# A change to a kernel

A Trainium2 kernel in raw Bass. Each change is traced through the code before it is run; then its result is given, and at the end why.

## The inputs

From the reference program:

~~~python
D_MODEL = 1024
BATCH = 1
SEQ = 128
DEPTH = 2
DEC_BATCH = 1
DEC_SEQ = 256
PAST_LEN = 128
GRID_W = 64
N_HEADS = 8
N_KV_HEADS = 4
HEAD_DIM = 64
KV_GROUP = N_HEADS // N_KV_HEADS
ROPE_THETA = 10000.0
Q_BLOCK = 128
ATTN_Q_W = N_HEADS * HEAD_DIM
ATTN_KV_W = N_KV_HEADS * HEAD_DIM
GMLP_GROUPS = 4
GMLP_CHUNK = 128
GMLP_GROUP_W = 128
GMLP_W = GMLP_GROUPS * GMLP_GROUP_W
DN_HEADS = 4
DN_DK = 128
DN_DV = 128
DN_W = DN_HEADS * DN_DV
DN_CHUNK = 64
CONV_K = 5
N_DIR = 2
N_BRANCH = 3
BRANCH_W = 512
IN_SIZES = (ATTN_Q_W, ATTN_KV_W, ATTN_KV_W, GMLP_W, GMLP_W, 3 * DN_W, N_DIR * DN_HEADS, N_DIR * DN_HEADS, DN_W, N_BRANCH * D_MODEL)
IN_W = sum(IN_SIZES)
FFN_DIM = 2816
N_EXPERTS = 8
TOP_K = 2
EXPERT_DIM = 1408
N_MOD = 6
EPS = 1e-6
kernel_name = 'hybrid_diffusion_prefix_trunk_step'
~~~

The reference program's inputs, by name, type and shape:

~~~text
x_prompt: float32 [1, 128, 1024]
x_sample: float32 [1, 256, 1024]
cache_attn_k: float32 [1, 2, 128, 4, 64]
cache_attn_v: float32 [1, 2, 128, 4, 64]
state_delta: float32 [1, 2, 2, 4, 128, 128]
c: float32 [1, 1024]
c_ctx: float32 [1024]
ada_w: float32 [2, 1024, 6144]
ada_b: float32 [2, 6144]
norms: float32 [2, 4, 1024]
w_in: float32 [2, 1024, 7184]
qk_norm: float32 [2, 2, 64]
gmlp_norm: float32 [2, 512]
gmlp_ws: float32 [2, 4, 128, 128]
gmlp_bs: float32 [2, 4, 128]
dn_conv: float32 [2, 5, 1536]
dn_a_log: float32 [2, 2, 4]
dn_dt_bias: float32 [2, 2, 4]
dn_norm: float32 [2, 128]
w_branch: float32 [2, 3, 512, 1024]
w_out: float32 [2, 1024, 1024]
ffn_w_gate: float32 [1, 1024, 2816]
ffn_w_up: float32 [1, 1024, 2816]
ffn_w_down: float32 [1, 2816, 1024]
moe_router: float32 [1, 1024, 8]
moe_w_gate: float32 [1, 8, 1024, 1408]
moe_w_up: float32 [1, 8, 1024, 1408]
moe_w_down: float32 [1, 8, 1408, 1024]
~~~

## The kernel

This version passes the check below. Parts that the changes do not touch are left out, as marked.

~~~python
import math
from contextlib import ExitStack
import numpy as np
import concourse.bass as bass
from concourse import mybir
F32 = mybir.dt.float32
F32R = mybir.dt.float32r
BF16 = mybir.dt.bfloat16
U32 = mybir.dt.uint32
I32 = mybir.dt.int32
ALU = mybir.AluOpType
ACT = mybir.ActivationFunctionType
AX = mybir.AxisListType
P = 128
D = 1024
KT = D // P
DEPTH = 2
CTX, LAT = 128, 256
TOK = CTX + LAT
NT = TOK // P
# ... lines 21 to 26 left out
NE, ED = 8, 1408
EPS = 1e-6
TOP_K, SLOTS = 2, P
SIDE, REST = 64, 6
VISITS = ((0, None), (1, 0), (None, 1), (2, 2), (None, 3), (3, None))
N_SIDE = 1 + max(s for _, s in VISITS if s is not None)
N_FIX = NE - sum(item is None for item, _ in VISITS)
FIRST = 1 + max(item for item, _ in VISITS if item is not None)
MAX_ITEMS = N_FIX + REST
NI = MAX_ITEMS + 1 + N_SIDE * SIDE // SLOTS
SIDE0 = (MAX_ITEMS + 1) * SLOTS
BY_RANK = ((0, None), (1, 0), (2, 2), (3, None), (4, None), (5, None), (None, 3), (None, 1))
def expert_at(item, side):
    return item if item is not None else MAX_ITEMS + 1 + side // 2
def rank_tables():
    at = [expert_at(item, side) for item, side in BY_RANK]
    first = [SLOTS * item - 1 if item is not None else SIDE0 + SIDE * side - 1 for item, side in BY_RANK]
# ... lines 44 to 49 left out
NSLOT = 4
SLOT = 4096
CROW = CTX + LAT + 4 * (CONV_K // 2)
COUT = CROW - (CONV_K - 1)
LAT0 = CTX + 4
SEG = ((0, 0, CTX), (1, CTX, TOK))
T_QKV, T_BA, T_A, T_BT, T_UV, T_G, T_Z = 0, 12, 13, 19, 20, 26, 50
# ... lines 57 to 125 left out
def build(nc, cst_d, x_prompt, x_sample, cache_k, cache_v, state_in, c, c_ctx, ada_w, ada_b, norms, w_in, qk_norm,
# ... lines 127 to 129 left out
    with ctx:
        def sb(name, n, dt=F32):
            return ctx.enter_context(nc.sbuf_tensor(name, [P, n], dt))
        def sem(name):
            return ctx.enter_context(nc.semaphore(name))
# ... lines 135 to 141 left out
        ring = sb_at("ring", NSLOT * SLOT)
        H = sb_at("hT", KT * TOK)
        GT = sb_at("gates", 24 * TOK)
        CV = sb_at("conv", 12 * COUT)
        KK_ = sb("ktok", NT * 512)
        OT = sb_at("oT", 12 * TOK)
        RX = sb_at("work", 10240)
# ... lines 149 to 153 left out
        def v3(ap, a):
            return ap.rearrange("p (a b) -> p a b", a=a)
        hT, xt = v3(H[:, :], KT), v3(RX[:, 0:NT * D], NT)
        steps = [CV[:, 0:D]] * NT, [H[:, D * t:D * (t + 1)] for t in range(NT)]
        junk = RX[:, 5120:6144]
        gain_rows = v3(RX[:, 3072:5120], 2), v3(OT[:, 2304:4352], 2)
# ... lines 160 to 166 left out
        ident, inclL, inclU, same, ones = (cst[:, i * P:(i + 1) * P] for i in range(5))
        rope = cst[:, 640:768].rearrange("p (t f a q) -> p t f a q", t=2, f=2, a=2)
        chsel = cst[:, 768:770]
        eps1, eps128, one1 = (cst[:, 770 + i:771 + i] for i in range(3))
# ... lines 171 to 182 left out
        mod = modv[:, :].rearrange("p (l a k s) -> p l a k s", l=DEPTH, a=6, k=KT)
# ... lines 184 to 210 left out
        def lane_bank(b, x, half=0):
# ... lines 212 to 257 left out
        def kk(n):
            m_off[1] += n
            assert m_off[1] <= NT * 512
            return KK_[:, m_off[1] - n:m_off[1]]
        xslots, yslots = (nc.dram_tensor(n, (NI * SLOTS, D), F32, kind="Internal").ap() for n in ("xslots", "yslots"))
# ... lines 263 to 265 left out
        ytok, xs = gt(D), gt(D)
        side_y = gt(512)
        esel = v3(gt(NT * SLOTS), NT)
        route = gt(NROUTE)
        tri, slot1 = route[:, 0:P], route[:, P:2 * P]
        before, item = v3(route[:, 2 * P:2 * P + NE * NE], NE), route[:, 2 * P + NE * NE:2 * P + NE * NE + NI]
        by_rank = v3(route[:, 2 * P + NE * NE + NI:NROUTE], 4)
        sel2 = tuple(kk(NT * NE).rearrange("p (t e) -> p t e", t=NT) for _ in range(2))
        rank = v3(kk(NT * NE), NT)
        cnt, nit, e_lo, e_hi = (kk(NE) for _ in range(4))
        tri8 = v3(kk(NE * NE), NE)
        own, own2, own3 = (v3(kk(NI * NE), NI) for _ in range(3))
        key, nrank, over, to_rest = (kk(NE) for _ in range(4))
        given = v3(kk(NE * 4), NE)
        looked = kk(NE * 4 * NE).rearrange("p (e a r) -> p e a r", e=NE, a=4)
        past = v3(kk(NT * NE), NT)
        it_e, it_lo = kk(NI), kk(NI)
        picks = tuple(v3(kk(NT * NE), NT) for _ in range(2))
        place2 = v3(kk(NT * 2), NT)
        row_of = kk(NT * 2).bitcast(U32)
        lrow = kk(TOK)
        w_upper = upper("w_upper_a", "work", 6144, SLOT), upper("w_upper_b", "conv", 0, SLOT)
        otS = upper("oT_split", "oT", 0, SLOT)
        side_x = v3(H[:, 0:2 * SIDE * KT], KT)
        side_ht = [v3(H[:, 1024 + SIDE * FE * a:1024 + SIDE * FE * (a + 1)], FE) for a in range(2)]
        side_xs = RX[:, 3072:3072 + D]
# ... lines 292 to 299 stand in the diff
        def small(n):
            off[0] += n
            assert off[0] <= SMALL
            return sm[:, off[0] - n:off[0]]
        ba = v3(small(48), NT)
        beta, gg, t1, t2, beg, edec, eg = (v3(small(24), NT) for _ in range(7))
        gcs = v3(small(24), NT)
        table = small(NI + 2).bitcast(I32)
# ... lines 308 to 312 left out
        vss, oss = small(3), small(12)
        xss, yss = small(3), small(3)
        m8, i8, i8f = (stats[:, 24 * i:24 * (i + 1)] for i in range(3))
        oh0, oh1, comb = (v3(small(24), NT) for _ in range(3))
        scP = small(KT * (ADA_M + ADA_W - 2)).rearrange("p (k m) -> p k m", k=KT)
        baw = OT[:, 4224:4352]
        baT = KK_[0:16, 1024:1024 + TOK]
# ... lines 320 to 322 left out
        banks = ctx.enter_context(nc.psum_tensor("bank", [P, 8 * 512], F32))
        B = [banks[:, 512 * i:512 * (i + 1)] for i in range(8)]
        def two(b, w):
            return banks[:, 512 * b:512 * (b + 2)].rearrange("p (b n) -> p b n", b=2)[:, :, 0:w]
        s_slot = [sem(f"slot{i}_full") for i in range(NSLOT)]
        S = {n: sem(n) for n in PER}
        (cst_in, mask_in, rows_in, x_in, bf_ok, rt_mm, rt_ev, side_out, sc_ok, ada_mm, ada_ev, ada_t, ada_cp, mod_ok, lw_in, cache_in, parked,
         unparked, kv_out, st_out, st_in, y_out, gu_g, gu_u, gu_s, gu_f, gu_hi, gu_h, w_hi, w_lo, down_mm, rl_mm, rl_e, ht_mm, ht_ev, route_in,
         ots_full, mw_hi, mv_lo, th_mm, hh_ok, hl_ok, ga_lo, mg_mm, msg_ok, mh_ok, ga_mm, ga_ev, dn_mm, yt_ok,
         route_ok, s_zero, zero_out, rows0, rows1, rows2, xs_in, ys_out, y_a, y_s, xo_ev, sp_turn, act_step, dve_step, pool_step) = (sem(n) for n in (
            "cst_in mask_in rows_in x_in bf_ok rt_mm rt_ev side_out sc_ok ada_mm ada_ev ada_t ada_cp mod_ok lw_in cache_in parked "
            "unparked kv_out st_out st_in y_out gu_g gu_u gu_s gu_f gu_hi gu_h w_hi w_lo down_mm rl_mm rl_e ht_mm ht_ev route_in "
            "ots_full mw_hi mv_lo th_mm hh_ok hl_ok ga_lo mg_mm msg_ok mh_ok ga_mm ga_ev dn_mm yt_ok "
            "route_ok s_zero zero_out rows0 rows1 rows2 xs_in ys_out y_a y_s xo_ev sp_turn act_step dve_step pool_step").split())
        H_BANK = (0, 1, 3, 4, 5, 7)
        moved = (rows0, rows1, rows2)
# ... lines 339 to 344 stand in the diff
        gate_order, turns = [], []
        for v, (item_v, side_v) in enumerate(VISITS):
            if item_v is not None:
                if side_v is not None:
                    both = [(side_v + a, b) for a, b in ((0, 0), (0, 1), (1, 0), (0, 2), (1, 1), (1, 2))]
# ... lines 350 to 382 left out
        def wait(eng, name, layer, n):
            if PER[name] * layer + n > 0:
                eng.wait_ge(S[name], PER[name] * layer + n)
        def linker(eng, step):
            n = [0]
            def link(ins):
                n[0] += 1
                ins.then_inc(step, 1)
                eng.wait_ge(step, n[0])
# ... lines 392 to 404 left out
        M_GU, M_DN, M_SLOT = 6, 4, 5
# ... lines 406 to 468 left out
        FF_LOOP = 4
# ... lines 470 to 529 left out
        def parts_to(j, first=0):
            return sum(len(M_PART[x]) for x in range(first, j))
        G_IT, D_IT, M_IT = parts_to(M_GU), parts_to(M_GU + M_DN, M_GU), parts_to(M_GU + M_DN)
# ... lines 533 to 580 left out
        def _(sp):
# ... lines 582 to 584 left out
            sp.dma_start(xt[:, 0], x_prompt[0]).then_inc(x_in, 16)
            sp.dma_start(xt[:, 1:3], x_sample[0].rearrange("(t p) n -> p t n", p=P)).then_inc(x_in, 16)
            for u, (kind, *at) in enumerate(order):
                if u == 1:
                    sp.wait_ge(rows_in, 96)
                if kind == "w" and at[1] == 4:
                    wait(sp, "xt_p", at[0], KT)
                    sp.dma_start(xpark.rearrange("p (t n) -> p t n", t=NT), xt).then_inc(parked, 16)
# ... lines 593 to 599 left out
                if kind == "w" and at[1] == 9:
                    sp.wait_ge(s_zero, at[0] + 1)
                    sp.dma_start((xslots, yslots)[at[0]].rearrange("(i p) n -> p i n", p=P),
                                 RX[:, 6144:7168].unsqueeze(1).to_broadcast([P, NI, D])).then_inc(zero_out, 16)
# ... lines 604 to 608 left out
                elif kind == "w":
# ... lines 610 to 612 left out
                    elif i < 18:
                        n0 = 256 * (i - 14)
                        src = w_branch[layer, :, :, n0:n0 + 256].rearrange("b (k p) n -> p (b k) n", p=P)
# ... lines 616 to 629 left out
            def moe_load(e, j, v):
# ... lines 631 to 634 left out
                if j < M_GU:
                    n0 = 512 * (j // 2)
                    for g, w in enumerate((moe_g, moe_u)):
                        src = w[0, ex, r, n0:n0 + n].rearrange("a (k p) n -> p (a k) n", p=P)
                        sp.dma_start(d[:, :, g], src).then_inc(m_sem(j, v), 16)
                else:
                    src = moe_d[0, ex, r, :].rearrange("a (k p) n -> p (a k) n", p=P)
                    sp.dma_start(d.rearrange("p k g n -> p k (g n)"), src).then_inc(m_sem(j, v), 16)
# ... lines 643 to 645 left out
            def store_out(i):
                for half in range(2):
                    sp.wait_ge(yt_ok, 2 * i + half + 1)
                    sp.dma_start(slot_rows(yslots, i)[:, 512 * half:512 * (half + 1)], ytok[:, 512 * half:512 * (half + 1)]).then_inc(ys_out, 16)
            def side_load(s):
                sp.dma_start(side_xs, slot_rows(xslots, MAX_ITEMS + 1 + s // 2)).then_inc(xs_in, 16)
# ... lines 652 to 678 left out
            sp.wait_ge(route_ok, 5)
            n_items = sp.value_load(table[0:1, NI:NI + 1], min_val=N_FIX, max_val=MAX_ITEMS)
            last_item = sp.value_load(table[0:1, NI + 1:NI + 2], min_val=N_FIX - 1, max_val=MAX_ITEMS - 1)
            expert_of = {}
            for v, j in loads[M_GU + M_DN:]:
# ... lines 684 to 686 left out
                if v not in expert_of:
                    x = expert_at(item, s)
                    expert_of[v] = sp.value_load(table[0:1, x:x + 1], min_val=0, max_val=NE - 1)
# ... lines 690 to 692 left out
                if j == M_SLOT and item is not None:
                    store_out(item - 1)
                    rows_load(v)
            with sp.Fori(FIRST, n_items) as i:
                e = sp.value_load(table[0:1, bass.ds(i, 1)], min_val=0, max_val=NE - 1)
                for j in range(M_GU + M_DN):
                    if j < M_SLOT:
                        m_used(sp, j + M_SLOT, m_last(j + M_SLOT), i - 1)
                    else:
                        m_used(sp, j - M_SLOT, m_last(j - M_SLOT), i)
                    sp.sem_inc(sp_turn, 1)
                    moe_load(e, j, None)
                    if j == M_SLOT:
# ... lines 706 to 712 stand in the diff
                sp.dma_start(dst, yrow[0][:, t]).then_inc(y_out, 16)
            sp.wait_ge(y_out, 16 * NT)
        @block.gpsimd
        def _(pool):
            link = linker(pool, pool_step)
            def bc(ap, n):
                return ap.unsqueeze(2).to_broadcast([ap.shape[0], ap.shape[1], n])
            st = v3(RX[:, 8192:8704], 4)
# ... lines 721 to 728 left out
            pool.dma_start(RX[:, 6144:6144 + NMASK], cst_d[:, NRES:NRES + NMASK]).then_inc(mask_in, 16)
            for layer in range(DEPTH):
                wait(pool, "xk", layer, 0)
                if layer == 0:
                    first = at_ring("w", 0, 0)
                    pool.wait_ge(s_slot[slot(first)], full(first))
                for dst, src in ((v3(baw, KT), w_in[layer, :, C_BA:C_BA + 16].rearrange("(k p) n -> p k n", p=P)),
                                 (ggain, gmlp_norm[layer].partition_broadcast(P)),
                                 (qkgain, qk_norm[layer].rearrange("a d -> (a d)").partition_broadcast(P)),
# ... lines 738 to 740 left out
                    pool.dma_start(dst, src).then_inc(lw_in, 16)
# ... lines 742 to 801 left out
                pool.dma_start(xt, xpark.rearrange("p (t n) -> p t n", t=NT)).then_inc(unparked, 16)
            wait(pool, "br_ev", 1, 8)
            pool.dma_start(route, cst_d[:, NRES + NMASK:NCST]).then_inc(route_in, 16)
            def row_at(t, j):
                return bass.IndirectOffsetOnAxis(row_of[:, 2 * t + j:2 * t + j + 1], axis=0)
            pool.wait_ge(zero_out, 16 * DEPTH)
            pool.wait_ge(ht_ev, 2 * NT)
            pool.wait_ge(route_ok, 6)
            for t in range(NT):
                for j in range(TOP_K):
                    pool.indirect_dma_start(xslots, row_at(t, j), h2tok[:, t], None).then_inc(moved[t], 16)
            n_items = pool.value_load(table[0:1, NI:NI + 1], min_val=N_FIX, max_val=MAX_ITEMS)
            for done in moved:
                pool.wait_ge(done, 32)
            for s in range(N_SIDE):
                pool.wait_ge(side_yt, FG + s + 1)
                if s:
                    pool.wait_ge(side_out, 32 * s)
                r0 = SIDE0 + SIDE * s
# ... lines 821 to 827 stand in the diff
                    pool.indirect_dma_start(yrow[j][:, t], None, yslots, row_at(t, j)).then_inc(moved[t], 16)
            pool.wait_ge(unparked, 16 * DEPTH)
            pool.wait_ge(kv_out, 32 * DEPTH)
            pool.wait_ge(st_out, 32 * DEPTH)
        @block.tensor
        def _(pe):
            mm = nc.tensor.matmul
            def tr(out, in_):
                return nc.tensor.transpose(out, in_, ident)
# ... lines 837 to 840 left out
            st = v3(RX[:, 8192:8704], 4)
            for i in range(4):
                tr(B[0][:, i * P:(i + 1) * P], st[:, i]).then_inc(rt_mm, 1)
# ... lines 844 to 877 left out
            def gain_row(layer, a, g, half, b):
                for k in range(4):
                    last = mm(B[b][:, k * P:(k + 1) * P], mod[:, layer, a, 4 * half + k, g:g + 1].to_broadcast([P, P]), ident,
                              start=True, stop=True)
                last.then_inc(S["gr_mm"], 1)
# ... lines 883 to 898 left out
            def token_tiles(layer, n, i, between=None):
                for g in range(2):
# ... lines 901 to 908 left out
                    for t in range(NT):
# ... lines 910 to 916 left out
                        ts = slice(t * P, (t + 1) * P)
# ... lines 918 to 927 left out
            for layer in range(DEPTH):
# ... lines 929 to 1004 left out
                for half in range(2):
                    wait(pe, "kvt_ev", layer, 4 + half)
                    for a in range(2):
                        for n in range(2):
                            src = (kcache if n else qkv[:, 0, 512:768]) if half == 0 else qkv[:, 1 + n, 512:768]
# ... lines 1010 to 1241 left out
                for t in range(NT):
                    if t == NT - 1:
                        pe.wait_ge(ada_cp, set_end(at["wo"]))
                    for half in range(2):
                        out, ts, low = y_of(t)[:, 512 * half:512 * (half + 1)], slice(t * P, (t + 1) * P), raw_unit(layer, 18 + half, True)
# ... lines 1247 to 1279 left out
                def gate_up(j, it=None):
                    first = 2 * j + (2 * FF_LOOP * it if it is not None else 0)
# ... lines 1282 to 1293 left out
                if layer == 0:
# ... lines 1295 to 1305 left out
                    for u in range(FF_DN):
# ... lines 1307 to 1311 left out
                        for t in range(NT):
                            if u == 0 and t == NT - 1:
                                pe.wait_ge(gu_h, FG)
                            ts = slice(t * P, (t + 1) * P)
# ... lines 1316 to 1325 left out
                else:
# ... lines 1327 to 1423 left out
                    def main_visit(i, v=None):
                        for j in range(M_GU):
                            if j < 2:
                                pe.wait_ge(ga_lo, 2 * i + j + 1)
                            if j == 0 and v is None:
                                pe.wait_ge(side_yt, FG + N_SIDE)
# ... lines 1430 to 1486 left out
                                side_slot(v + 1, 9)
                            elif pair_next(v):
                                side_slot(after(v), 1)
                    for v, (item_v, side_v) in enumerate(VISITS):
                        if item_v is not None and side_v is not None:
# ... lines 1492 to 1507 stand in the diff
            link = linker(act, act_step)
            def copy(out, in_):
                return go(out, in_, ACT.Copy)
            act.wait_ge(rt_ev, 5)
            go(scP[:, :, ADA_W - 2:ADA_W], rows[:, 160:176].rearrange("p (s k) -> p k s", s=2), ACT.Silu).then_inc(sc_ok, 1)
            def y_root(layer, idx, t):
                wait(act, "y_mm", layer, NT * idx + t + 1)
                link(go(junk, y_of(t), ACT.Square, accum_out=yss[:, t:t + 1]))
                go(yss[:, t:t + 1], yss[:, t:t + 1], ACT.Sqrt, bias=eps1, scale=1.0 / D).then_inc(S["y_rt"], 1)
            def x_root(layer, idx, t):
                if layer or idx:
                    wait(act, "xk", layer, t + 1 if idx else t + 1 - NT)
                link(go(junk, xt[:, t], ACT.Square, accum_out=xss[:, t:t + 1]))
                go(xss[:, t:t + 1], xss[:, t:t + 1], ACT.Sqrt, bias=eps1, scale=1.0 / D).then_inc(S["x_rt"], 1)
            def row_copies(layer, idx, qs, bank):
                for q in qs:
                    wait(act, "gr_mm", layer, 4 * idx + q + 1)
                    copy(gain_rows[idx][:, q // 2, 512 * (q % 2):512 * (q % 2 + 1)], B[bank[q]][:, :]).then_inc(S["gr_ev"], 1)
            def h_upper(layer, idx, split=True, between=None):
                act.wait_ge(mod_ok, 4 * layer + 2 * idx + 1)
                for k in range(0, KT, 2):
# ... lines 1529 to 1531 left out
                    for s, lo, hi in SEG:
                        last = go(hT[:, k, lo:hi], B[T_BANK[k % 4]][:, lo:hi], ACT.Identity, bias=mod[:, layer, 3 * idx, k, s:s + 1],
                                  scale=mod[:, layer, 3 * idx + 1, k, s:s + 1])
                    last.then_inc(S["h_a"], 1)
                    if split:
                        for i, made in enumerate(("h_a", "h_d")):
                            wait(act, made, layer, 4 * idx + k // 2 + 1)
                            copy(hT_hi[:, k + i], hT[:, k + i]).then_inc(S["h_hi"], 1)
            def upper_w(layer, i, m):
# ... lines 1541 to 1551 left out
                copy(upper_block(layer, i, m), wblock(layer, i, m)).then_inc(S["w_up"], 1)
            def ff_upper(j, it=None, only=slice(0, 2)):
# ... lines 1554 to 1556 left out
                for raw, hi, _ in ff_parts(j)[only]:
                    copy(hi, raw).then_inc(w_hi, 1)
            def ada_copy(units, b, buf):
                act.wait_ge(ada_mm, units[-1] + 1)
                copy(buf[:, 0:512], B[b][:, :]).then_inc(ada_ev, 1)
            for layer in range(DEPTH):
                at = ADA_AT[layer]
                def evac(n, out, func=ACT.Copy, width=512):
                    wait(act, "proj_mm", layer, n + 1)
                    src = B[token_bank(n)] if T_A <= n < T_G or n >= T_Z else feature_bank(n)
                    go(out, src[:, 0:width], func).then_inc(S["proj_ev"], 1)
# ... lines 1568 to 1582 left out
                copy(ba_hi, v3(baw, KT)).then_inc(S["w_up"], 1)
                wait(act, "pads", layer, 1)
                for j in range(12):
                    wait(act, "proj_mm", layer, j + 1)
                    copy(pre[:, j, 2:2 + CTX], feature_bank(j)[:, 0:CTX])
                    copy(pre[:, j, CTX + 6:CTX + 6 + LAT], feature_bank(j)[:, CTX:TOK]).then_inc(S["proj_ev"], 1)
# ... lines 1589 to 1592 left out
                copy(baT, feature_bank(T_BA)[0:16, 0:TOK]).then_inc(S["proj_ev"], 1)
# ... lines 1594 to 1596 left out
                for t in range(NT):
                    wait(act, "proj_mm", layer, T_A + t + 1)
                    for a in range(2):
                        src = B[token_bank(T_A + t)][:, 256 * a:256 * a + 256].rearrange("p (b c d) -> p b c d", b=2, c=2)
                        dst = qkv[:, t, 256 * a:256 * a + 256].rearrange("p (c b d) -> p b c d", b=2, c=2)
# ... lines 1602 to 1607 left out
                    go(CV[:, 4 * t * COUT:4 * (t + 1) * COUT], CV[:, 4 * t * COUT:4 * (t + 1) * COUT], ACT.Silu).then_inc(S["silu"], 1)
                wait(act, "silu", layer, 3)
                go(GT[:, 12 * CROW:12 * CROW + 8 * COUT], CV[:, 0:8 * COUT], ACT.Square).then_inc(S["dsq"], 1)
                for m in range(2):
                    upper_w(layer, 5, m)
                wait(act, "dst", layer, 1)
                go(dsq[:, 0], B[2][:, 0:COUT], ACT.Sqrt, bias=eps128, scale=float(DK))
                go(dsq[:, 1], B[3][:, 0:COUT], ACT.Sqrt, bias=eps1).then_inc(S["droot"], 1)
# ... lines 1616 to 1618 left out
                copy(ba, v3(B[0][:, 0:48], NT)).then_inc(S["proj_ev"], 1)
# ... lines 1620 to 1622 left out
                go(asq, qkv[:, :, 0:768], ACT.Square).then_inc(S["a_sq"], 1)
# ... lines 1624 to 1650 left out
                for i in range(6):
                    wait(act, "kvt_mm", layer, i + 1)
                    dst = vtok[:, i] if i < 3 else ktok[:, i - 3]
# ... lines 1654 to 1666 left out
                for i in range(n_at + 4):
                    if i < n_at:
# ... lines 1669 to 1675 left out
                        for b in range(2):
                            h = 8 * t + 4 * (j // 2) + 2 * b + j % 2
                            last = go(Pb[:, i % 2, b, 0:w], B[2 + 2 * (i % 2) + b][:, 0:w], ACT.Exp, bias=anm[:, 2 * i + b:2 * i + b + 1],
                                      accum_out=ars[:, h:h + 1])
# ... lines 1680 to 1809 left out
                else:
                    h_upper(layer, 1, False)
                    act.wait_ge(ht_mm, 2 * NT)
                    for n in range(2 * NT):
                        copy(h2tok[:, n // 2, 512 * (n % 2):512 * (n % 2 + 1)], B[H_BANK[n]][:, :]).then_inc(ht_ev, 1)
                    act.wait_ge(route_ok, 2)
                    go(m8[:, 1::8], m8[:, 1::8], ACT.Exp).then_inc(rl_e, 1)
                    go(vss, vss, ACT.Copy).then_inc(ys_out, 1)
                    def gathered(i):
                        for half in range(2):
                            act.wait_ge(ga_mm, 2 * i + half + 1)
                            copy(xg_hi[:, 4 * half:4 * half + 4], v3(B[4 + half][:, :], 4)).then_inc(ga_ev, 1)
                    def hidden_upper(b, i):
                        act.wait_ge(th_mm, M_BLK * i + b + 1)
                        n = b_width(b) // P
                        copy(ehid_hi[:, 4 * b:4 * b + n], v3(B[TURN_BANK[b]][:, 0:n * P], n)).then_inc(hh_ok, 1)
# ... lines 1826 to 1833 left out
                    def out_half(half, i):
                        act.wait_ge(dn_mm, D_IT * i + D_IT)
                        copy(ytok[:, 512 * half:512 * (half + 1)], B[OUT_BANK[half]][:, :]).then_inc(yt_ok, 1)
                    def side_rows(s):
                        act.wait_ge(side_t, turned("rows", s))
                        copy(side_x[:, 0:4], v3(B[ROWS_AT[0]][:, :], 4))
                        copy(side_x[:, 4:8], v3(B[ROWS_AT[1]][:, :], 4)).then_inc(side_u, 1)
# ... lines 1841 to 1852 left out
                    def side_outs(s):
                        act.wait_ge(side_mm, side_done(s, M_GU + M_DN - 1))
                        if s > 1:
                            act.wait_ge(side_out, 32 * (s - 1))
                        copy(side_y[s % 2], B[SIDE_DOWN[s % 2]][:, :]).then_inc(side_yt, 1)
                    def pair_upper(i, v):
# ... lines 1859 to 1898 left out
                        act.wait_ge(ys_out, 32 * i + 1)
                        ahead_of(9)
                        for half in range(2):
                            out_half(half, i)
                    def item_upper(i, last, v=None):
# ... lines 1904 to 1920 left out
                                ahead(j, h, i)
                        if n_side is not None:
                            side_rows(n_side)
                        act.wait_ge(ys_out, 32 * i + 1)
                        if not last:
# ... lines 1926 to 1933 stand in the diff
                    gathered(0)
                    for v, (item_v, side_v) in enumerate(VISITS):
                        if item_v is not None and side_v is not None:
# ... lines 1937 to 1965 stand in the diff
            link = linker(dve, dve_step)
            def note(ins, name, layer, n):
                ins.then_inc(S[name], 1)
                wait(dve, name, layer, n)
            def note1(ins, signal):
# ... lines 1971 to 1975 left out
            for i, (lo, n) in enumerate(((0, 64), (64, 96), (160, 24), (184, 120))):
# ... lines 1977 to 1979 left out
            def ada_take(units, b):
# ... lines 1981 to 1983 left out
                dst = mod[:, layer].rearrange("p a k s -> p (a k) s")[:, 4 * i0:4 * (i0 + n_u)].rearrange("p (u m) s -> p u m s", u=n_u)
                bias = adab[:, layer, 4 * i0:4 * (i0 + n_u)].rearrange("p (u m) -> p u m", u=n_u).unsqueeze(3).to_broadcast([P, n_u, 4, 2])
                v.tensor_tensor(dst, B[b][:, 0:8 * n_u].rearrange("p (m u s) -> p u m s", m=4, u=n_u), bias, ALU.add).then_inc(ada_cp, 1)
                for i in [i0 + u for u in range(n_u) if i0 + u in ADA_DONE]:
# ... lines 1988 to 1992 left out
                    v.tensor_tensor(m, m, bc(nrmT[:, layer, g], 2), ALU.mult).then_inc(mod_ok, 1)
            def add_step(layer, idx, t):
                wait(dve, "y_rt", layer, NT * idx + t + 1)
                link(v.reciprocal(yss[:, t:t + 1], yss[:, t:t + 1]))
                link(v.scalar_tensor_tensor(steps[idx][t], y_of(t), yss[:, t:t + 1], gain_rows[idx][:, 0 if t == 0 else 1], ALU.mult, ALU.mult))
                v.tensor_tensor(xt[:, t], xt[:, t], steps[idx][t], ALU.add).then_inc(S["xk"], 1)
            def x_diag(layer, idx, t):
                wait(dve, "x_rt", layer, NT * idx + t + 1)
                link(v.reciprocal(xss[:, t:t + 1], xss[:, t:t + 1]))
                v.tensor_scalar(diag[:, t], ident, xss[:, t:t + 1], None, ALU.mult).then_inc(S["x_dg"], 1)
            def h_lower(layer, idx, split=True, between=None):
# ... lines 2004 to 2006 left out
                dve.wait_ge(mod_ok, 4 * layer + 2 * idx + 1)
# ... lines 2008 to 2021 left out
            for layer in range(DEPTH):
# ... lines 2023 to 2027 left out
                if layer == 0:
# ... lines 2029 to 2032 left out
                    v.tensor_copy(lmask[:, :], RX[:, 6144:6144 + NMASK]).then_inc(bf_ok, 1)
# ... lines 2034 to 2062 left out
                for j in range(8):
                    wait(dve, "dst", layer, j + 2)
# ... lines 2065 to 2071 left out
                v.tensor_reduce(ass, asq.rearrange("p t (h d) -> p (t h) d", d=HD), AX.X, ALU.add).then_inc(S["a_ss"], 1)
# ... lines 2073 to 2299 left out
                if layer == 0:
# ... lines 2301 to 2311 left out
                    wait(dve, "gr_ev", layer, 8)
# ... lines 2313 to 2319 left out
                else:
                    h_lower(layer, 1, False)
                    ada_take(at["nb"], 7)
                    dve.wait_ge(rl_mm, 1)
                    v.tensor_copy(lrow[0:NE], B[6][0:NE, 0:TOK]).then_inc(route_ok, 1)
                    dve.wait_ge(rl_mm, 2)
# ... lines 2326 to 2332 left out
                    v.tensor_tensor(m8[:, 1::8], m8[:, 1::8], m8[:, 0::8], ALU.subtract).then_inc(route_ok, 1)
# ... lines 2334 to 2339 left out
                    v.tensor_tensor(sel, *picks, ALU.add).then_inc(route_ok, 1)
                    dve.wait_ge(rl_mm, 3)
                    dve.wait_ge(route_ok, 3)
                    link(v.tensor_tensor(rank, v3(B[6][:, 32:56], NT), sel, ALU.mult))
                    v.tensor_tensor(esel, slot1.unsqueeze(1).to_broadcast([P, NT, SLOTS]), bc(rank[:, :, 0], SLOTS),
                                    ALU.is_equal).then_inc(route_ok, 1)
                    link(v.tensor_copy(cnt, B[6][:, 56:64]))
                    def choose_items():
# ... lines 2348 to 2373 left out
                        v.tensor_scalar(table[:, NI + 1:NI + 2], e_hi[:, NE - 1:NE], 1.0, None, ALU.subtract).then_inc(route_ok, 1)
                    def place_rows():
# ... lines 2376 to 2382 left out
                        at, first, room, jump, rest = (x.unsqueeze(1).to_broadcast([P, NT, NE])
# ... lines 2384 to 2396 left out
                        v.tensor_copy(row_of, place2.rearrange("p t j -> p (t j)")).then_inc(route_ok, 1)
# ... lines 2398 to 2420 left out
                    def hidden_gate(b, i):
                        n = b_width(b)
                        dve.wait_ge(msg_ok, M_BLK * i + b + 1)
                        v.tensor_tensor(ehid[:, 0:n], B[GU_BANK[b][1]][:, 0:n], esg[:, 0:n], ALU.mult).then_inc(mh_ok, 1)
                    def half_lower(j, h, i, s=None):
# ... lines 2426 to 2431 stand in the diff
                            if b:
                                hidden_lower(b - 1, i)
                            half_lower(2 * b + 3, 0, i)
                            hidden_gate(b, i)
                            half_lower(2 * b + 3, 1, i)
# ... lines 2437 to 2442 left out
                        n_item, n_side = following(v_) if v_ is not None else (i + 1, None)
# ... lines 2444 to 2449 left out
                    def pair_lower(i, v_):
                        a, c = VISITS[v_][1], VISITS[v_ + 1][1]
# ... lines 2452 to 2470 left out
                        n_item, n_side = following(v_)
# ... lines 2472 to 2480 left out
                    lower(1, 0)
                    choose_items()
                    place_rows()
                    for v_, (item_v, side_v) in enumerate(VISITS):
                        if item_v is not None and side_v is not None:
# ... lines 2486 to 2512 stand in the diff
_OUTS = [(1, CTX, D), (1, LAT, D), (1, DEPTH, CTX, KVH, HD), (1, DEPTH, CTX, KVH, HD), (1, DEPTH, 2, DNH, DK, DK)]
def kernel(**inputs):
    import concourse.bacc as _bacc
    from concourse.bass_utils import run_bass_kernel_spmd as _run
    nc = _bacc.Bacc("TRN2", target_bir_lowering=False, num_devices=1)
    arrays = {"constants": constants()}
    args = [nc.dram_tensor("constants", (P, NCST), F32, kind="ExternalInput").ap()]
    for name in _INS:
        a = np.ascontiguousarray(inputs[name])
        arrays[f"in_{name}"] = a
        args.append(nc.dram_tensor(f"in_{name}", a.shape, mybir.dt.from_np(a.dtype), kind="ExternalInput").ap())
    args.append(nc.dram_tensor("xpark", (P, KT * TOK), F32, kind="Internal").ap())
    for i, shape in enumerate(_OUTS):
        args.append(nc.dram_tensor(f"out_{i}", shape, F32, kind="ExternalOutput").ap())
# ... lines 2527 to 2529 left out
~~~

## The check

Each version is built for the chip and then run in the instruction-level simulator with its race detector on. The run must end, and the outputs must be finite and agree with the reference within bounds. A version can fail by a data race, a semaphore race, a deadlock, NaN or inf, wrong values, a read of memory that it has not written, or a refusal by the build. The simulator fills memory that was never written with NaN and refuses most reads of bytes that still belong to an earlier tile.

## Change 1, to the kernel above

~~~diff
--- before.py
+++ after.py
@@ -292,8 +292,12 @@
         side_h, side_sg = ([RX[:, 4096 + 512 * i + 256 * a:4096 + 512 * i + 256 * (a + 1)] for a in range(2)] for i in range(2))
         side_y = side_y, RX[:, 5120:5632]
         h2tok = v3(H[:, :], NT)
-        yrow = h2tok, v3(ring[:, 0:NT * D], NT)
-        grow, gjunk = v3(ring[:, SLOT:SLOT + 2 * D], 2), ring[:, 2 * SLOT:2 * SLOT + D]
+        yrow = h2tok, v3(RX[:, 3072:3072 + NT * D], NT)
+        gjunk = ring[:, 2 * SLOT:2 * SLOT + D]
+        grow = (KK_[:, 0:512], KK_[:, 1024:1536]), (OT[:, 4096:4608], CV[:, 4096:4608])
+        gain_dram = nc.dram_tensor("gain_rows", (2, D), F32, kind="Internal").ap()
+        last_at = kk(NT * 2)
+        last_sel = H[:, 2432:2432 + NT * SLOTS], H[:, 2816:2816 + SLOTS]
         def set_end(units):
             return ADA_SET[units[-1]] + 1
         off = [0]
@@ -339,6 +343,10 @@
         Y_BANK, T_BANK, ROW_BANK = (4, 6, 0), (2, 3, 4, 5), (6, 7, 4, 5)
         def y_of(t):
             return banks[:, 512 * Y_BANK[t]:512 * Y_BANK[t] + D]
+        LAST_BANK = (0, 1), (4, 5), (2, 7)
+        def last_bank(t):
+            a, b = LAST_BANK[t]
+            return banks[:, :].rearrange("p (b n) -> p b n", b=8)[:, a:b + 1:b - a]
         GU_BANK, TURN_BANK, OUT_BANK = ((0, 1), (6, 7), (0, 1)), (2, 3, 2), (3, 6)
         SIDE_BANK, SIDE_DOWN, ROWS_AT = (4, 5), (7, 1), (0, 2)
         side_mm, side_s, side_g, side_t, side_u, side_yt = gu_g, gu_s, gu_f, gu_u, gu_h, gu_hi
@@ -706,7 +714,6 @@
                         store_out(i - 1)
                         sp.wait_ge(ga_mm, 2 * i + 2)
                         sp.dma_start(xs, slot_rows(xslots, i + 1)).then_inc(xs_in, 16)
-            store_out(last_item)
             for t in range(NT):
                 sp.wait_ge(xo_ev, t + 1)
                 dst = y_prompt[0] if t == 0 else y_sample[0, (t - 1) * P:t * P, :]
@@ -821,7 +828,16 @@
                 for x in range(2):
                     pool.dma_start(yslots[r0:r0 + SIDE, 512 * x:512 * (x + 1)], side_y[s % 2][CH[x]]).then_inc(side_out, 16)
             pool.wait_ge(side_out, 32 * N_SIDE)
-            pool.wait_ge(ys_out, 32 * n_items + 1)
+            pool.wait_ge(mod_ok, 4 * DEPTH)
+            for g in range(2):
+                dst = gain_dram[g].rearrange("(k p) -> p k", p=P)
+                pool.dma_start(dst, mod[:, DEPTH - 1, 5, :, g], allow_slow_non_contiguous=True).then_inc(side_out, 16)
+            pool.wait_ge(side_out, 32 * N_SIDE + 32)
+            for g in range(2):
+                for half in range(2):
+                    src = gain_dram[g, 512 * half:512 * (half + 1)]
+                    pool.dma_start(grow[g][half], src.partition_broadcast(P)).then_inc(side_out, 16)
+            pool.wait_ge(ys_out, 32 * n_items - 31)
             link(nc.gpsimd.tensor_tensor(place2, place2, place2, ALU.subtract))
             for t in range(NT):
                 for j in range(TOP_K):
@@ -1492,16 +1508,33 @@
                             pair_visit(item_v, v)
                         elif item_v is not None:
                             main_visit(item_v, v)
-                    pe.wait_ge(route_ok, 5)
+                    pe.wait_ge(route_ok, 7)
+                    for t in range(NT):
+                        last = tr(B[7][:, t * P:(t + 1) * P], last_sel[0][:, t * P:(t + 1) * P])
+                    last.then_inc(rl_mm, 1)
                     n_items = pe.value_load(table[0:1, NI:NI + 1], min_val=N_FIX, max_val=MAX_ITEMS)
                     with pe.Fori(FIRST, n_items) as i:
                         main_visit(i)
                 if at["n4"]:
                     wait(pe, "xk", layer, NT + 2)
                     ada_quads(at["n4"], 7)
-            pe.wait_ge(mod_ok, 4 * DEPTH)
-            for q, b in enumerate((0, 1, 5, 7)):
-                gain_row(DEPTH - 1, 5, q // 2, q % 2, b)
+            def gathered_rows(t, half):
+                mm(B[LAST_BANK[t][half]][:, :], ident, yrow[0][:, t, 512 * half:512 * (half + 1)], start=True, stop=False)
+            def last_rows(t, half):
+                return mm(B[LAST_BANK[t][half]][:, :], esel[:, t], ytok[:, 512 * half:512 * (half + 1)], start=t == 0, stop=True)
+            pe.wait_ge(y_s, NT)
+            gathered_rows(2, 0)
+            pe.wait_ge(y_a, NT + 1)
+            pe.wait_ge(y_s, NT + 1)
+            last_rows(0, 0)
+            last_rows(0, 1).then_inc(S["gr_mm"], 1)
+            gathered_rows(1, 0)
+            gathered_rows(1, 1)
+            last_rows(1, 0)
+            last_rows(1, 1).then_inc(S["gr_mm"], 1)
+            gathered_rows(2, 1)
+            last_rows(2, 0)
+            last_rows(2, 1).then_inc(S["gr_mm"], 1)
         @block.scalar
         def _(act):
             go = nc.scalar.activation
@@ -1926,8 +1959,12 @@
                             for j in (M_GU + 2, M_GU + 3):
                                 for h in parts_of(j + 2 - M_GU - M_DN):
                                     ahead(j, h, i)
-                        for half in range(2):
-                            out_half(half, i)
+                        if not last:
+                            for half in range(2):
+                                out_half(half, i)
+                    def scaled(t):
+                        act.wait_ge(moved[t], 64)
+                        go(yrow[0][:, t], yrow[0][:, t], ACT.Copy, scale=m8[:, 8 * t:8 * t + 1]).then_inc(y_a, 1)
                     for j in range(2):
                         for h in parts_of(j):
                             m_upper(act, j, h, 0)
@@ -1937,29 +1974,27 @@
                             pair_upper(item_v, v)
                         elif item_v is not None:
                             item_upper(item_v, False, v)
-                    act.wait_ge(route_ok, 5)
+                    act.wait_ge(rl_mm, 4)
+                    copy(esel, v3(B[7][:, 0:NT * SLOTS], NT))
                     last_item = act.value_load(table[0:1, NI + 1:NI + 2], min_val=N_FIX - 1, max_val=MAX_ITEMS - 1)
                     with act.Fori(FIRST, last_item) as i:
                         item_upper(i, False)
                     item_upper(last_item, True)
+                    for t in range(NT):
+                        scaled(t)
+                    link(go(vss, vss, ACT.Sqrt, bias=eps1, scale=0.0))
+                    act.wait_ge(dn_mm, D_IT * last_item + D_IT)
+                    copy(ytok[:, 0:512], B[OUT_BANK[0]][:, :]).then_inc(y_a, 1)
                     break
-            link(go(vss, vss, ACT.Sqrt, bias=eps1, scale=0.0))
-            for q, b in enumerate((0, 1, 5, 7)):
-                wait(act, "gr_mm", DEPTH - 1, 4 + q + 1)
-                copy(grow[:, q // 2, 512 * (q % 2):512 * (q % 2 + 1)], B[b][:, :]).then_inc(S["gr_ev"], 1)
-            def scaled(t):
-                act.wait_ge(moved[t], 64)
-                go(yrow[0][:, t], yrow[0][:, t], ACT.Copy, scale=m8[:, 8 * t:8 * t + 1]).then_inc(y_a, 1)
             def sum_root(t):
-                act.wait_ge(y_s, t + 1)
-                link(go(gjunk, yrow[0][:, t], ACT.Square, accum_out=vss[:, t:t + 1]))
+                if t == 0:
+                    act.wait_ge(y_s, NT + 2)
+                else:
+                    wait(act, "gr_mm", DEPTH - 1, 4 + t + 1)
+                link(go(v3(gjunk, 2), v3(yrow[0][:, 0], 2) if t == 0 else last_bank(t), ACT.Square, accum_out=vss[:, t:t + 1]))
                 go(vss[:, t:t + 1], vss[:, t:t + 1], ACT.Sqrt, bias=eps1, scale=1.0 / D).then_inc(S["y_rt"], 1)
-            scaled(0)
-            scaled(1)
-            sum_root(0)
-            scaled(2)
-            sum_root(1)
-            sum_root(2)
+            for t in range(NT):
+                sum_root(t)
         @block.vector
         def _(dve):
             v = nc.vector
@@ -2426,6 +2461,18 @@
                         if s is not None and h == 0:
                             dve.wait_ge(side_mm, side_done(s, j))
                         m_lower(dve, v, j, h, i, mv_lo)
+                    def select_last():
+                        link(v.tensor_scalar(own[:, 0, 0:1], e_hi[:, NE - 1:NE], -float(SLOTS), float(SLOTS + 1), ALU.mult, ALU.add))
+                        link(v.tensor_scalar(last_at, place2.rearrange("p t j -> p (t j)"), own[:, 0, 0:1], None, ALU.add))
+                        first, second = last_sel
+                        for t in range(NT):
+                            ts = first[:, t * P:(t + 1) * P]
+                            v.tensor_scalar(ts, slot1, last_at[:, 2 * t:2 * t + 1], m8[:, 8 * t:8 * t + 1], ALU.is_equal, ALU.mult)
+                            link(v.tensor_scalar(second, slot1, last_at[:, 2 * t + 1:2 * t + 2], m8[:, 8 * t + 1:8 * t + 2], ALU.is_equal, ALU.mult))
+                            last = v.tensor_tensor(ts, ts, second, ALU.add)
+                            if t < NT - 1:
+                                link(last)
+                        last.then_inc(route_ok, 1)
                     def item_lower(i, last, v_=None):
                         for b in range(M_BLK - 1):
                             lower(2 * b + 2, i)
@@ -2486,27 +2533,33 @@
                             pair_lower(item_v, v_)
                         elif item_v is not None:
                             item_lower(item_v, False, v_)
+                        if v_ == 1:
+                            select_last()
                     last_item = dve.value_load(table[0:1, NI + 1:NI + 2], min_val=N_FIX - 1, max_val=MAX_ITEMS - 1)
                     with dve.Fori(FIRST, last_item) as i:
                         item_lower(i, False)
                     item_lower(last_item, True)
+                    for t in range(NT):
+                        dve.wait_ge(y_a, t + 1)
+                        v.scalar_tensor_tensor(yrow[0][:, t], yrow[1][:, t], m8[:, 8 * t + 1:8 * t + 2], yrow[0][:, t],
+                                               ALU.mult, ALU.add).then_inc(y_s, 1)
+                    dve.wait_ge(dn_mm, D_IT * last_item + D_IT)
+                    v.tensor_copy(ytok[:, 512:], B[OUT_BANK[1]][:, :]).then_inc(y_s, 1)
                     break
-            def y_sum(t):
-                dve.wait_ge(y_a, t + 1)
-                v.scalar_tensor_tensor(yrow[0][:, t], yrow[1][:, t], m8[:, 8 * t + 1:8 * t + 2], yrow[0][:, t],
-                                       ALU.mult, ALU.add).then_inc(y_s, 1)
-            def y_add(t):
+            wait(dve, "gr_mm", DEPTH - 1, 5)
+            v.tensor_tensor(v3(yrow[0][:, 0], 2), v3(yrow[0][:, 0], 2), last_bank(0), ALU.add).then_inc(y_s, 1)
+            dve.wait_ge(y_s, NT + 2)
+            dve.wait_ge(side_out, 32 * N_SIDE + 96)
+            for t in range(NT):
+                if t:
+                    wait(dve, "gr_mm", DEPTH - 1, 4 + t + 1)
+                src = v3(yrow[0][:, 0], 2) if t == 0 else last_bank(t)
+                for half in range(2):
+                    last = v.tensor_tensor(yrow[1][:, t, 512 * half:512 * (half + 1)], src[:, half], grow[min(t, 1)][half], ALU.mult)
+                link(last)
                 wait(dve, "y_rt", DEPTH - 1, NT + t + 1)
-                wait(dve, "gr_ev", DEPTH - 1, 8)
                 link(v.reciprocal(vss[:, t:t + 1], vss[:, t:t + 1]))
-                link(v.scalar_tensor_tensor(yrow[0][:, t], yrow[0][:, t], vss[:, t:t + 1], grow[:, 0 if t == 0 else 1], ALU.mult, ALU.mult))
-                v.tensor_tensor(yrow[0][:, t], yrow[0][:, t], xt[:, t], ALU.add).then_inc(xo_ev, 1)
-            y_sum(0)
-            y_sum(1)
-            y_add(0)
-            y_sum(2)
-            y_add(1)
-            y_add(2)
+                v.scalar_tensor_tensor(yrow[0][:, t], yrow[1][:, t], vss[:, t:t + 1], xt[:, t], ALU.mult, ALU.add).then_inc(xo_ev, 1)
 _INS = ["x_prompt", "x_sample", "cache_attn_k", "cache_attn_v", "state_delta", "c", "c_ctx", "ada_w", "ada_b", "norms", "w_in",
         "qk_norm", "gmlp_norm", "gmlp_ws", "gmlp_bs", "dn_conv", "dn_a_log", "dn_dt_bias", "dn_norm", "w_branch", "w_out",
         "ffn_w_gate", "ffn_w_up", "ffn_w_down", "moe_router", "moe_w_gate", "moe_w_up", "moe_w_down"]
~~~

### Trace

1. The hunks, in order.
- Layout: `yrow[1]` moves from `ring` to `RX[:, 3072:6144]`. `grow` becomes slices of `KK_`, `OT`, `CV`. New are `gain_dram`, `last_at` (6 words from `kk`) and `last_sel` in `H[2432:2944]`.
- `LAST_BANK` is (0,1), (4,5), (2,7), with `last_bank(t)` a two-bank view.
- SP: `store_out(last_item)` is removed.
- Pool: gain rows travel through `gain_dram` on `side_out`; the `ys_out` wait becomes `32 * n_items - 31`.
- PE: waits `route_ok` 7, transposes `last_sel[0]` into `B[7]`, increments `rl_mm`; the tail matmuls replace `gain_row`.
- ACT: `out_half` is skipped on the last item; `B[7]` is copied to `esel`; `scaled`, the `ytok` half-0 copy and `sum_root` are reordered.
- DVE: `select_last` is new, after visit 1; the tail is rewritten.

2. Semaphore counts.
- `route_ok`: the passing code reaches 6 with the `row_of` copy, `select_last` adds 7, and PE waits for 7.
- `rl_mm`: DVE waits up to 3 in the old code, the transposes give 4, ACT waits for 4.
- `ys_out`: 1 from the `vss` copy plus 32 per stored item. With `n_items - 1` stores the total is 32·n_items − 31, which equals the new wait.
- `side_out`: N_SIDE = 4 gives 128, two DMAs give 160, four more give 224. DVE waits 128 + 96 = 224. Each wait is for a full total.
- `y_a`: 1 to 3 from `scaled`, 4 from the `ytok` copy. `y_s`: 1 to 3 from the sums, 4 from the `ytok` copy, 5 from the add for tile 0.
- `gr_mm`: the old tail raised it from 4 to 8 in the last layer, the new tail from 4 to 7. The waits are 5, 6 and 7, and all can be met.

3. Do the `grow` slices overwrite live data? `KK_` holds `sel2`, `rank`, `own` and `row_of`. N_FIX = 8 − 2 = 6, MAX_ITEMS = 12, NI = 13 + 2 = 15.
- Offsets: `sel2` 48, `rank` 24 (72), four vectors 32 (104), `tri8` 64 (168), `own`×3 360 (528), 32 more (560), `given` 32 (592), `looked` 256 (848), `past` 24 (872), `it_e`/`it_lo` 30 (902), `picks` 48 (950), `place2` 950:956, `row_of` 956:962, `lrow` 962:1346, `last_at` 1346:1352. This assumes no `kk` call in the lines left out.
- 1352 ≤ 1536, so the assert holds. `place2` and `row_of` lie in the gap 512:1024 and survive.
- `e_hi`, `own[:, 0, 0:1]` and `last_at` are overwritten. Their last use is `select_last`, on DVE after visit 1. The grow DMAs follow `side_out` 128, which needs `side_yt` of side 3, visit 4. Those matmuls need DVE lower work issued after `select_last`, so a chain exists.
- `OT[4096:4608]` and `CV[4096:4608]` start just past `otS` and `w_upper_b`, each of size SLOT. `OT` has 12·384 = 4608 words. COUT = 392 − 4 = 388 with CONV_K 5, so `CV` has 4656. Both slices are in bounds.

4. Does `yrow[1]` collide in `RX`? It covers `side_xs` (3072:4096), `side_h`/`side_sg` (4096:5120), `side_y[1]` (5120:5632) and `junk`. The gathers come after `pool.wait_ge(side_out, 32 * N_SIDE)`, when all side work has been stored. `w_upper_a` starts at 6144 and `xt` ends at 3072, so neither overlaps.

5. Are the gathers still clear of the last item? They now run while it computes. Its rows in `yslots` were never stored, but the `zero_out` DMA of layer 1 zeroed `yslots`, and Pool waits `zero_out` 32, so they read zero. The target `h2tok` is `H`; `last_sel[0]` there was read by transposes that precede the `Fori` loop. FIRST = 4 and `n_items` ≥ 6, so items 4 and 5 at least run after them, and the `ys_out` wait covers the store of item 4.

6. `last_sel` against side buffers. `side_ht` ends at 1024 + 64·FE·2; with FE = 1408/128 = 11 that is 2432, exactly the start of `last_sel`. `second` starts at 2432 + 384 = 2816 and ends at 2944 ≤ 3072. Inside `select_last`, the write of `ts` has no link of its own, but the next instruction's `link` wait follows it on the same engine. The index is place + 1 − 128·(n_items − 1), matched against `slot1`.

7. `B[7]` at the transposes. It is `GU_BANK[1][1]` and `SIDE_DOWN[0]`. PE writes it after visit 5, item 3. The down matmuls of item 3 need `hidden_gate` to have read it, so the old readers are finished. The next PE write is block 1 of item 4. ACT copies `esel` before `item_upper(4)`; the waits that hold that matmul behind later ACT work are in lines left out. The copy itself carries no increment, so its order to PE rests on later ACT increments.

8. Tail banks against the last down output. OUT_BANK is (3, 6); the tail uses 0, 1, 2, 4, 5, 7. `gathered_rows(2, 0)` writes `B[2]`, a TURN_BANK, after the last down matmuls, which depend on its readers. Its `start=True` group stays open while other banks take `first_mm`; the zero region is one bank, so the group survives. `last_rows` reads `ytok` after `y_a` 4 and `y_s` 4. Tile 0 uses `start=True` on banks 0 and 1, and DVE adds the result with one PSUM input.

9. Readers of `last_bank(t)` for t = 1, 2. ACT runs `wait(act, "gr_mm", DEPTH - 1, 4 + t + 1)` and then `go(v3(gjunk, 2), ... last_bank(t), ACT.Square, accum_out=...)`. DVE runs the same `wait(dve, "gr_mm", DEPTH - 1, 4 + t + 1)` and then `v.tensor_tensor(yrow[1][:, t, ...], src[:, half], grow[...], ALU.mult)` with `src = last_bank(t)`. Is one ordered after the other?
- t = 1, banks 4 and 5: DVE waits `y_rt` NT + 2 only after `link(last)`, that is after its PSUM reads. Before them it has seen `y_rt` NT + 1, from `sum_root(0)`.
- ACT goes from `sum_root(0)` straight to the Square of tile 1; its last wait on DVE was `y_s` 5, which precedes those reads.
- So after `sum_root(0)` ACT reads 1024 columns of banks 4 and 5, while DVE does a reciprocal, one 1024-wide op, and then reads bank 4. Nothing orders them, and the times are close.
- t = 2, banks 2 and 7: DVE has seen only `y_rt` NT + 2, and ACT's Square of tile 2 follows that increment directly. The same gap is present.
- The Trainium skill, page "PSUM — Partial Sum Buffer", states that two engines on one bank and quadrant at once collide, a ScalarE read with a VectorE read included, and that such readers can get wrong data. Both reads cover all 128 partitions.

10. Remaining places. For t = 0 both engines read SBUF `yrow[0][:, 0]` after `y_s` 5; DVE's overwrite follows `y_rt`. The ACT Square with a step across banks 2 and 7 stays within the partition. The strided store to `gain_dram` sets `allow_slow_non_contiguous`. No wait cycle appears among `y_s`, `y_a` and `gr_mm`.

11. Weighing. Counts, layout and accumulation groups close. The one fault shown by printed lines is the unordered ACT and DVE read of banks 4, 5 and then 2, 7, missing on every schedule. The doubt is whether the detector reports two reads of one bank. The forecast is a PSUM bank conflict, met at tile 1 of the tail.

Verdict before the run: it fails with a data race (chance of passing: 36 in 100).

### Result

The version failed with a data race.

~~~text
PsumBankConflict: PSUM bank conflict (core 0): Activation READ(bank) and the earlier DVE READ(bank) both use PSUM bank 4, partitions 0-31, and nothing orders them: the earlier instruction is DVE instruction #1296 and engine Activation is only synchronized with DVE instructions through #1291.
Prior Instruction I-17157 : DVE TensorTensor wait:S[gr_mm]>=14 out=[dt.float32@work_set+4096:[[10240, 128], [1, 512]]] in=[dt.float32@bank_set+2048:[[4096, 128], [1, 512]], dt.float32@oT_set+4096:[[4608, 128], [1, 512]]] op=AluOpType.mult 
Current Instruction I-14437 : ACT Activation wait:S[gr_mm]>=14 out=[dt.float32@ring_set+8192:[[16384, 128], [1, 1024]], dt.float32@small_set+478:[[882, 128], [1, 1]]] in=[dt.float32@bank_set+2048:[[4096, 128], [1, 1024]], 0, 1, 0] func=ActivationFunctionType.Square  update:S[act_step]++1
~~~

## Why change 1 failed

Another version passed the same check. Against the failing version:

~~~diff
--- before.py
+++ after.py
@@ -343,10 +343,9 @@
         Y_BANK, T_BANK, ROW_BANK = (4, 6, 0), (2, 3, 4, 5), (6, 7, 4, 5)
         def y_of(t):
             return banks[:, 512 * Y_BANK[t]:512 * Y_BANK[t] + D]
-        LAST_BANK = (0, 1), (4, 5), (2, 7)
+        LAST_BANK = (0, 1), (4, 5), (2, 3)
         def last_bank(t):
-            a, b = LAST_BANK[t]
-            return banks[:, :].rearrange("p (b n) -> p b n", b=8)[:, a:b + 1:b - a]
+            return two(LAST_BANK[t][0], 512)
         GU_BANK, TURN_BANK, OUT_BANK = ((0, 1), (6, 7), (0, 1)), (2, 3, 2), (3, 6)
         SIDE_BANK, SIDE_DOWN, ROWS_AT = (4, 5), (7, 1), (0, 2)
         side_mm, side_s, side_g, side_t, side_u, side_yt = gu_g, gu_s, gu_f, gu_u, gu_h, gu_hi
@@ -817,7 +816,7 @@
             for t in range(NT):
                 for j in range(TOP_K):
                     pool.indirect_dma_start(xslots, row_at(t, j), h2tok[:, t], None).then_inc(moved[t], 16)
-            n_items = pool.value_load(table[0:1, NI:NI + 1], min_val=N_FIX, max_val=MAX_ITEMS)
+            last_item = pool.value_load(table[0:1, NI + 1:NI + 2], min_val=N_FIX - 1, max_val=MAX_ITEMS - 1)
             for done in moved:
                 pool.wait_ge(done, 32)
             for s in range(N_SIDE):
@@ -837,7 +836,7 @@
                 for half in range(2):
                     src = gain_dram[g, 512 * half:512 * (half + 1)]
                     pool.dma_start(grow[g][half], src.partition_broadcast(P)).then_inc(side_out, 16)
-            pool.wait_ge(ys_out, 32 * n_items - 31)
+            pool.wait_ge(ys_out, 32 * last_item + 1)
             link(nc.gpsimd.tensor_tensor(place2, place2, place2, ALU.subtract))
             for t in range(NT):
                 for j in range(TOP_K):
@@ -2552,12 +2551,13 @@
             dve.wait_ge(side_out, 32 * N_SIDE + 96)
             for t in range(NT):
                 if t:
-                    wait(dve, "gr_mm", DEPTH - 1, 4 + t + 1)
+                    wait(dve, "y_rt", DEPTH - 1, NT + t + 1)
                 src = v3(yrow[0][:, 0], 2) if t == 0 else last_bank(t)
                 for half in range(2):
                     last = v.tensor_tensor(yrow[1][:, t, 512 * half:512 * (half + 1)], src[:, half], grow[min(t, 1)][half], ALU.mult)
                 link(last)
-                wait(dve, "y_rt", DEPTH - 1, NT + t + 1)
+                if t == 0:
+                    wait(dve, "y_rt", DEPTH - 1, NT + 1)
                 link(v.reciprocal(vss[:, t:t + 1], vss[:, t:t + 1]))
                 v.scalar_tensor_tensor(yrow[0][:, t], yrow[1][:, t], vss[:, t:t + 1], xt[:, t], ALU.mult, ALU.add).then_inc(xo_ev, 1)
 _INS = ["x_prompt", "x_sample", "cache_attn_k", "cache_attn_v", "state_delta", "c", "c_ctx", "ada_w", "ada_b", "norms", "w_in",
~~~

The tail makes tile 1's sum live in `last_bank(1)`, banks 4 and 5, and gives it two readers. ACT's `sum_root` runs `wait(act, "gr_mm", DEPTH - 1, 4 + t + 1)` and then the Square; DVE runs `wait(dve, "gr_mm", DEPTH - 1, 4 + t + 1)` and then the `tensor_tensor` with `grow`. Both appear in the message with `wait:S[gr_mm]>=14`, at offset 2048 = 4·512, bank 4; the second operand at `oT_set+4096` is `grow[1][0]`. DVE's wait on `y_rt` comes only after `link(last)`, and ACT's last wait on DVE, `y_s` NT + 2, precedes these reads, so I-17157 and I-14437 are unordered.

The rule comes from the Trainium skill, page "PSUM — Partial Sum Buffer": two engines may not use one bank × quadrant at once, reads against reads included. The message agrees. On a chip an overlap raises `PSUM_COLLISION` and readers can get wrong data, so the harm is real. The original kernel held this sum in SBUF (`yrow[0]`), outside that rule.

The repair puts `wait(dve, "y_rt", DEPTH - 1, NT + t + 1)` before DVE's reads for t > 0. `y_rt` rises on the Sqrt, which `link` holds behind the Square's completion, and the Square waited on `gr_mm`. That is a cure, for tiles 1 and 2.

The trace in hindsight. The ninth step decided it: same `gr_mm` wait on both engines, `y_rt` waited only after the PSUM reads, bank 4 of tile 1. The result settles the last step's doubt: the detector does report two reads of one bank. Tile 2's conflict on banks 2 and 7 was not reported, since the check failed at tile 1; the repair moves that tile to banks 2 and 3, and its wait covers those reads too. Steps 3, 6 and 7 rested on left-out lines or unprinted values: no hidden `kk` call, DVE ordering before the `grow` loads, FE = 11, and the waits that hold PE off `B[7]`.

To carry over. When a change leaves a result in PSUM for both ScalarE and VectorE to read, check that one reader waits on the other's completion. A shared wait on the producing matmul does not order them, and two reads of one bank × quadrant collide.
